# A change to a kernel

A Trainium2 kernel in Tile. Each change is traced through the code before it is run; then its result is given, and at the end why.

## The inputs

From the reference program:

~~~python
D_MODEL = 1024
BATCH = 1
SEQ = 512
DEPTH = 2
CHUNK = 64
N_A = max(1, DEPTH // 2)
N_B = DEPTH - N_A
GDN_HEADS = 8
GDN_HEAD_DIM = 128
GDN_WIDTH = GDN_HEADS * GDN_HEAD_DIM
CONV_WIDTH = 4
SB_HEADS = 16
SB_HEAD_DIM = 64
SB_WIDTH = SB_HEADS * SB_HEAD_DIM
Q_BLOCK = 128
EPS = 1e-6
DEPTH_2 = 1
ATT_HEADS = 16
ATT_KV_HEADS = 2
ATT_HEAD_DIM = 64
WINDOW = 128
ROPE_DIM = ATT_HEAD_DIM // 4
ROPE_THETA = 500000.0
ML_HEADS = 8
ML_QK_DIM = 64
ML_V_DIM = 128
ML_CHUNK = 64
GATE_CAP = 15.0
PEER_HEADS = 8
PEER_KEY_DIM = 128
N_KEYS = 128
N_EXPERTS = N_KEYS * N_KEYS
PEER_TOPK = 16
PEER_TOKEN_BLOCK = 128
ATT_Q_W = ATT_HEADS * ATT_HEAD_DIM
ATT_KV_W = ATT_KV_HEADS * ATT_HEAD_DIM
ML_QK_W = ML_HEADS * ML_QK_DIM
ML_V_W = ML_HEADS * ML_V_DIM
IN_SPLITS = (ATT_Q_W, ATT_KV_W, ATT_KV_W, ML_QK_W, ML_QK_W, ML_V_W, ML_HEADS, ML_HEADS, ML_V_W, D_MODEL, D_MODEL)
IN_WIDTH = ATT_Q_W + 2 * ATT_KV_W + 2 * ML_QK_W + 2 * ML_V_W + 2 * ML_HEADS + 2 * D_MODEL
def setup_inputs(seed=0):
    out = dict(first_inputs(seed))
    for name, value in second_inputs(seed + 1).items():
        if name != "x":
            out[name + "_2"] = value
    return out
def setup_inputs(seed=0):
    import zlib
    import numpy as np
    out = dict(_drawn_inputs(seed))
    spreads = {}
    factors = {'norm_g': 3.134,
     'o_gain_a': 4.105,
     'kv_norm_g': 5.047,
     'b_ada_kv': 3.674,
     'k_gain': 8.0,
     'q_gain_b': 8.0,
     'ml_i_bias_2': 64.0,
     'q_norm_gain_2': 37.782,
     'k_norm_gain_2': 33.661,
     'attn_sinks_2': 64.0,
     'ml_out_norm_gain_2': 30.4,
     'norm1_gain_2': 2.878,
     'norm2_gain_2': 8.0}
    for name, (base, spread) in spreads.items():
        noise = np.random.default_rng([zlib.crc32(name.encode()), seed]).standard_normal(out[name].shape)
        drawn = base * np.exp(spread * noise) if base else spread * noise
        out[name] = __import__('jax').numpy.asarray(drawn.astype(out[name].dtype))
    for name, factor in factors.items():
        out[name] = (out[name] * factor).astype(out[name].dtype)
    return out
~~~

## The kernel

This version passes the check below. Parts that the changes do not touch are left out, as marked.

~~~python
# ... lines 1 to 5 stand in the diff
from concourse import mybir
from concourse._compat import with_exitstack
F32 = mybir.dt.float32
F32R = mybir.dt.float32r
I32 = mybir.dt.int32
U32 = mybir.dt.uint32
BF16 = mybir.dt.bfloat16
AF = mybir.ActivationFunctionType
ALU = mybir.AluOpType
AX = mybir.AxisListType
P = 128
T = 512
D = 1024
KC = D // P
NT = T // P
# ... lines 21 to 25 left out
class Net:
    def __init__(self, ctx, tc, a, dump=None):
        self.ctx, self.tc, self.nc, self.a = ctx, tc, tc.nc, a
        self._dump = dump
        self.const = ctx.enter_context(tc.tile_pool(name="const", bufs=1))
        self.xp = ctx.enter_context(tc.tile_pool(name="xp", bufs=1))
        self.psst = ExitStack()
        self.ps = self.psst.enter_context(tc.tile_pool(name="ps", bufs=2, space=bass.MemoryType.PSUM))
        self.uid = 0
        self.rms, self.spare = None, []
        self.wstack = ExitStack()
        ctx.callback(self.wstack.close)
        self.ring(2, 3, 2)
    def dump(self, name, ap):
        if self._dump and name in self._dump:
            self.nc.sync.dma_start(self._dump[name], ap)
    def ring(self, blocks, raw, split, part=KC):
# ... lines 43 to 46 left out
        self.ws = self.wstack.enter_context(self.tc.tile_pool(name=f"ws{self.uid}", bufs=split, side="right"))
    def pj(self):
        if self.spare:
            tag = self.spare.pop(0)
            if tag != "pj":
                return self.pg(tag)
        self.uid += 1
        return self.ps.tile([P, 512], F32, tag="pj", name=f"pj{self.uid}")
    def psum(self, stack, **bufs):
        self.uid += 1
        self.pp = stack.enter_context(self.tc.tile_pool(name=f"pp{self.uid}", bufs=1, space=bass.MemoryType.PSUM))
        self.pbufs = bufs
        self.tag = next(iter(bufs))
    def pg(self, tag=None):
        self.uid += 1
        tag = tag or self.tag
        return self.pp.tile([P, 512], F32, tag=tag, name=f"{tag}{self.uid}", bufs=self.pbufs[tag])
# ... lines 64 to 75 left out
    def split(self, h, l, src, ea=None, eb=None):
        nc = self.nc
        if ea is None:
            nc.scalar.activation(h, src, AF.Copy)
        else:
            ea.tensor_copy(h, src)
        return (eb or nc.vector).tensor_tensor(l, src, h.bitcast(F32), op=ALU.subtract)
    def mm3(self, out, lh, ll, rh, rl, start, stop):
        mm = self.nc.tensor.matmul
        mm(out, lh, rh, start=start, stop=False)
        mm(out, lh, rl, start=False, stop=False)
        mm(out, ll, rh, start=False, stop=stop)
    def colsum(self, out, sq, n, first=True, last=True):
        for i in range(NT):
            self.nc.tensor.matmul(out[:, i:i + 1], sq[:, i * P:(i + 1) * P], self.ones[:, :1], start=first and i == 0,
                                  stop=last, skip_group_check=True)
    def rsqrt(self, pool, src, shape, scale, name, bufs=None):
        nc = self.nc
        n = math.prod(shape)
        v = pool.tile([P, n], F32, tag=f"rv{n}", name=f"rv_{name}", **({} if bufs is None else {"bufs": bufs}))
        nc.vector.tensor_scalar(v, src, scale, EPS, op0=ALU.mult, op1=ALU.add)
        nc.gpsimd.tensor_tensor(v, v, self.mhalf[:, :n], op=ALU.pow)
        return v
    def rows_of(self, cols, psum=None):
        p = self.pg(psum)
        for i in range(NT):
            self.nc.tensor.transpose(p[:, i * P:(i + 1) * P], cols[:, i:i + 1].to_broadcast([P, P]), self.ident)
        return p
# ... lines 104 to 109 left out
        self.ident, self.ones, sel = self.load_const(const, ("id", "one", "sel"))
# ... lines 111 to 123 left out
        t = tp.tile([P, D], F32, tag="ada", name="c_tanh")
        nc.scalar.activation(t, c, AF.Tanh, scale=0.5)
# ... lines 126 to 128 left out
    def ada(self, pool, w, j, bias, out, off=False):
        nc = self.nc
        self.uid += 1
        raw = pool.tile([P, D], F32, tag="ada", name=f"ada{self.uid}")
        nc.sync.dma_start(raw, w[j])
        if not off:
            return lambda: nc.vector.tensor_tensor_reduce(raw, raw, self.c_rep, 1.0, bias, ALU.mult, ALU.add, out)
        def two():
            nc.gpsimd.tensor_tensor(raw, raw, self.c_rep, op=ALU.mult)
            nc.scalar.activation(raw, raw, AF.Copy, accum_out=out)
            nc.vector.tensor_tensor(out, out, bias, op=ALU.add)
        return two
    def rstd(self, pool, xT, name, psum=None):
        nc = self.nc
        v, self.rms = self.rms, None
        if v is None:
            sums = [None, None]
            for k in range(KC):
                sq = pool.tile([P, T], F32, tag="sq", name=f"sq_{name}{k}", bufs=KC if name == "l0" else 3)
                sums[k % 2] = self.square(xT[:, k], sq, sums[k % 2], nc.gpsimd if k % 2 else nc.vector)
            v = self.mean(sums, name)
        return self.rows_of(v, psum)
    def square(self, x, sq, before, eng):
        self.nc.scalar.activation(sq, x, AF.Square)
        if before is not None:
            eng.tensor_tensor(sq, sq, before, op=ALU.add)
        return sq
    def mean(self, sq, name):
        p = self.pj()
        for n, s in enumerate(sq):
            self.colsum(p, s, 1, n == 0, n == len(sq) - 1)
        return self.rsqrt(self.const, p[:, :NT], [NT], 1.0 / D, name)
    def modnorm(self, pool, xT, r, scale, shift, H, L, name, tag="n", bufs=None):
        for k in range(KC):
            self.modnorm_block(pool, xT, r, scale, shift, H, L, name, k, tag, bufs)
    def modnorm_block(self, pool, xT, r, scale, shift, H, L, name, k, tag="n", bufs=None):
        nc = self.nc
        n = pool.tile([P, T], F32, tag=tag, name=f"n_{name}{k}", **({} if bufs is None else {"bufs": bufs}))
        if shift is None:
            nc.vector.scalar_tensor_tensor(n, xT[:, k], scale[:, k:k + 1], r, op0=ALU.mult, op1=ALU.mult)
        else:
# ... lines 170 to 175 stand in the diff
        raws = []
        for j in range(n):
            raw = self.wr.tile([P, KC, P], F32, tag="raw", name=f"wr{self.uid}_{j}")
            nc.sync.dma_start(raw[:, ks], w[j0 + j][:, ks])
            raws.append(raw)
        parts = {}
        def at(k):
            f = k // self.part
            if f not in parts:
                fs = slice(max(f * self.part, ks.start), min((f + 1) * self.part, ks.stop))
                wh = self.ws.tile([P, self.blocks, self.part, P], F32R, tag="wh", name=f"wh{self.uid}")
                wl = self.ws.tile([P, self.blocks, self.part, P], F32R, tag="wl", name=f"wl{self.uid}")
                o = slice(fs.start - f * self.part, fs.stop - f * self.part)
                for j, raw in enumerate(raws):
                    self.split(wh[:, j, o], wl[:, j, o], raw[:, fs], eb=nc.gpsimd if self.uid % 9 else nc.vector)
                parts[f] = wh, wl
            wh, wl = parts[f]
# ... lines 193 to 198 stand in the diff
            at = self.wtile(w, j0 + g, n, ks)
            if self.part == KC:
                for k in range(ks.start, ks.stop):
                    at(k)
            for j in range(n):
                p = self.pj()
# ... lines 205 to 211 stand in the diff
            n = min(2, nblk - g)
            at = self.wtile(w, j0 + g, n)
            for i2 in range(0, NT, 2):
                p = self.pj()[:, :2 * n * P].rearrange("p (i c) -> p i c", i=2)
                for i in range(2):
                    tt = slice((i2 + i) * P, (i2 + i + 1) * P)
                    for k in range(KC):
                        self.mm3(p[:, i].rearrange("p (j c) -> p j c", j=n), H[:, k, tt], L[:, k, tt], *at(k), k == 0, k == KC - 1)
                cb(g, n, i2, p)
    def proj_small(self, w16, act, cb):
        H, L = act
        p = self.pg()
        for i in range(NT):
            for k in range(KC):
                self.mm3(p[:, i * 16:(i + 1) * 16], H[:, k, i * P:(i + 1) * P], L[:, k, i * P:(i + 1) * P],
# ... lines 227 to 232 stand in the diff
            src = x_in(j) if first else held.pop(j)
            out = x_out[:, j] if last else src
            if gate is None:
                nc.vector.tensor_tensor(out, src, p, op=ALU.add)
            else:
                nc.vector.scalar_tensor_tensor(out, p, gate[:, j:j + 1], src, op0=ALU.mult, op1=ALU.add)
            held[j] = out
# ... lines 240 to 246 stand in the diff
def _layout_cols(widths):
    o = 0
    for name, w in widths:
        COLS[name] = (o, w)
        o += w
    return o
_layout_cols([("norm_g", 16), ("b_ada", 48), ("kv_norm_g", 8), ("b_ada_kv", 16),
              ("conv_w", 96), ("o_gain", 1), ("k_gain", 1), ("q_gain", 1),
              ("norm1", 8), ("qn", 64), ("kn", 64), ("ml_gain", 8), ("norm2", 8),
              ("alog", 1), ("dtb", 1), ("mib", 1), ("mfb", 1), ("sink", 16), ("invf", 8)])
# ... lines 257 to 267 stand in the diff
        H_, DH = 8, 128
        self.mods = self.const.tile([P, 64], F32, name="mods")
        m = lambda o, n=8: self.mods[:, o:o + n]
# ... lines 271 to 277 stand in the diff
            ac = st.enter_context(tc.tile_pool(name="g_adac", bufs=1))
            hH = hp.tile([P, KC, T], F32R, tag="hH", name="hH")
            hL = hp.tile([P, KC, T], F32R, tag="hL", name="hL")
            act = (hH, hL)
            w = a["w_in_a"]
            rts = ExitStack()
            rt = rts.enter_context(tc.tile_pool(name="g_rt", bufs=1))
            with tc.tile_pool(name="g_t", bufs=2) as tmp, tc.tile_pool(name="g_ada0", bufs=self.A0) as ap0:
                xT = self.xtile("x0")
                self.ada_setup(ac, ap)
# ... lines 288 to 297 stand in the diff
                    if k % 2 == 0:
                        for cb, (p, raw) in first.items():
                            nc.sync.dma_start(raw[:, k:k + 2], w[cb][:, k:k + 2])
                        if k == 0:
                            nc.sync.dma_start(w16[0], a["w16_a"])
                            self.split(w16[1], w16[2], w16[0])
                    for j in (8 + k, k):
                        self.ada(ap0, a["w_ada"][0], j, self.col("b_ada", j, 1), self.mod0[:, j:j + 1], j in self.OFF)()
                    nc.vector.scalar_tensor_tensor(sc[:, k:k + 1], self.mod0[:, 8 + k:9 + k], 1.0, self.col("norm_g", k, 1),
                                                   op0=ALU.add, op1=ALU.mult)
                    self.modnorm_block(tmp, xT, r, sc, self.mod0[:, :8], hH, hL, "l0", k)
                    for cb, (p, raw) in first.items():
                        if k % 2 == 0:
                            parts[cb] = [tmp.tile([P, 2, P], F32R, tag=f"w0{s}", name=f"w0{s}{cb}_{k}", bufs=self.WB) for s in "hl"]
                            self.split(*parts[cb], raw[:, k:k + 2], eb=nc.gpsimd)
                        wh, wl = parts[cb]
# ... lines 314 to 320 stand in the diff
            pb, pa = pba[0:8], pba[32:40]
            G, beta, beg, kd, t1, t2, rm = (rt.tile([8, T], F32, name=f"r_{n}") for n in ("G", "beta", "beg", "kd", "t1", "t2", "rm"))
            dtb = self.col("dtb")[:8]
            nea = rw.tile([8, 1], F32, name="nea")
            nc.scalar.activation(nea, self.col("alog")[:8], AF.Exp)
            nc.scalar.activation(t1, pa, AF.Abs, bias=dtb)
            nc.scalar.activation(t1, t1, AF.Exp, scale=-1.0)
# ... lines 328 to 336 left out
            nc.vector.tensor_tensor(kd.rearrange("p (n c) -> p n c", c=64), Gc[:, :, 63:64].to_broadcast([8, 8, 64]), Gc,
                                    op=ALU.subtract)
            nc.scalar.activation(kd, kd, AF.Exp)
            nc.scalar.activation(beta, pb, AF.Tanh, scale=0.5)
            nc.vector.tensor_scalar(beta, beta, 0.5, 0.5, op0=ALU.mult, op1=ALU.add)
            nc.vector.tensor_tensor(beg, beta, t2, op=ALU.mult)
            pc = self.pg("n")
            for q, rr in enumerate((G, beta, beg, kd)):
                for i in range(NT):
                    nc.tensor.transpose(pc[:, (q * NT + i) * 8:(q * NT + i + 1) * 8], rr[:, i * P:(i + 1) * P], self.ident[:8, :8])
            gcol = rw.tile([P, 4, NT, 8], F32, name="gcol")
            nc.vector.tensor_copy(gcol, pc[:, :4 * NT * 8].rearrange("p (q i h) -> p q i h", q=4, i=NT))
            rr = rw.tile([P, T], F32R, name="rr")
            nc.vector.memset(rr.bitcast(F32), 0.0)
            self.split(rr[0:8], rr[32:40], G)
            self.split(rr[64:72], rr[96:104], beta)
            rts.close()
            self.hs = st.enter_context(tc.tile_pool(name="g_hs", bufs=1))
            hd = st.enter_context(tc.tile_pool(name="g_hd", bufs=1))
# ... lines 356 to 361 left out
            def conv(cb, p):
                t = hd.tile([P, T], F32, tag="y", name=f"y{cb}", bufs=self.YB)
                cw = lambda j: cwh[:, j * 24 + cb:j * 24 + cb + 1]
                nc.scalar.activation(t, p, AF.Identity, scale=cw(3))
                for s in (1, 2, 3):
                    nc.vector.scalar_tensor_tensor(t[:, s:], p[:, :T - s], cw(3 - s), t[:, s:], op0=ALU.mult, op1=ALU.add)
                th = hd.tile([P, T], F32, tag="th", name=f"th{cb}", bufs=2)
                nc.scalar.activation(th, t, AF.Tanh)
                nc.vector.scalar_tensor_tensor(t, th, 1.0, t, op0=ALU.add, op1=ALU.mult)
                y[cb] = t
            def silu_z(cb, p):
                t = hd.tile([P, T], F32, tag="z", name=f"z{cb}", bufs=4)
                nc.scalar.activation(t, p, AF.Tanh, scale=0.5)
                nc.vector.scalar_tensor_tensor(t, t, 1.0, p, op0=ALU.add, op1=ALU.mult)
                y[24 + cb] = t
            late = [(w_, j0 + j, bias[:, j:j + 1], o[:, j:j + 1]) for w_, j0, n, bias, o in (
                (a["w_ada"][0], 16, 8, self.col("b_ada", 16, 8), self.mod0[:, 16:24]),
                (a["w_ada_kv"], 0, 16, self.col("b_ada_kv"), self.modk),
                (a["w_ada"][1], 0, 24, self.col("b_ada", 24, 24), self.mod1)) for j in range(n)]
            came = [self.ada(ap, *late.pop(0)) for _ in range(2)]
            owed = [0.0]
            def aside(ins):
                owed[0] += self.RATE
                if owed[0] < 1:
                    return
                owed[0] -= 1
                if came:
                    with tc.issue_after(ins.ins):
                        came.pop(0)()
# ... lines 391 to 430 stand in the diff
    def rep(self, j, rr):
# ... lines 432 to 445 stand in the diff
        sq = new("sq", [T], 2)
        pk = self.pg()
        for i in range(NT):
            nc.tensor.transpose(pk[:, i * P:(i + 1) * P], k[:, i * P:(i + 1) * P], self.ident)
        for i in range(NT):
            tt = slice(i * P, (i + 1) * P)
            nc.scalar.activation(sq[:, tt], pk[:, tt], AF.Square, accum_out=ss[:, i:i + 1])
        nc.vector.tensor_scalar(ss, ss, EPS, None, op0=ALU.add)
# ... lines 454 to 480 stand in the diff
                tt = slice((i2 + i) * P, (i2 + i + 1) * P)
                for j, x in enumerate((kb, q)):
# ... lines 483 to 511 stand in the diff
            if lv > 1:
                pW = self.pg()
                for i in range(NT):
                    nc.tensor.transpose(pW[:, i * P:(i + 1) * P], X[:, i], self.ident)
                XT = new(f"XT{v}", [NT, P])
                nc.scalar.copy(XT, v4(pW))
            pY = self.pg()
            for i in range(NT):
# ... lines 520 to 544 stand in the diff
            pr, qr = slice(b * 64, b * 64 + 64), slice(64 - b * 64, 128 - b * 64)
            R, pS = ps[:, b * 256:b * 256 + P], ps[:, b * 256 + P:b * 256 + 256]
            if S is not None:
# ... lines 548 to 553 stand in the diff
                if S is None:
                    nc.vector.tensor_copy(S2, pS)
# ... lines 556 to 563 stand in the diff
            nc.scalar.activation(u[:, i], o[:, i], AF.Square, accum_out=ss[:, i:i + 1])
        for _ in range(2):
            nc.vector.tensor_tensor(ss, ss, rq, op=ALU.mult)
# ... lines 567 to 575 stand in the diff
        nc = self.nc
        xs = {}
        def cb(g, n, i2, p):
            w = 2 * n
            x = pool.tile([P, T], F32, tag="nsq", name=f"nsq_{name}{g}_{i2}", bufs=3)[:, :w * 128]
            x = x.rearrange("p (i a b) -> p i a b", i=2, b=64)
            pv = p.rearrange("p i (a b) -> p i a b", b=64)
            nc.scalar.activation(x, pv, AF.Square)
            ss = pool.tile([P, 2, w], F32, tag=f"nss{w}", name=f"nss_{name}{g}_{i2}")
            nc.vector.tensor_reduce(ss, x, axis=AX.X, op=ALU.add)
            r = self.rsqrt(pool, ss.rearrange("p i a -> p (i a)"), [2 * w], 1.0 / 64, f"{name}{g}_{i2}")
            r = r.rearrange("p (i a) -> p i a", i=2).unsqueeze(3).to_broadcast([P, 2, w, 64])
            nc.vector.tensor_tensor(x, pv, r, op=ALU.mult)
            if after is not None:
                after(x, i2)
            xs[i2] = x
            if i2 < NT - 2:
                return
            for j in range(n):
                for which in (0, 1)[:1 if swap is None else 2]:
                    pT = self.pg(self.TT)
                    for t2 in range(0, NT, 2):
                        src = xs[t2][:, :, 2 * j:2 * j + 2]
                        if which:
                            sw = pool.tile([P, 2, 2, 64], F32, tag="nsw", name=f"nsw_{name}{g}_{t2}")
                            for e in range(2):
                                nc.gpsimd.tensor_copy(sw[:, :, e], src[:, :, 1 - e])
                            src = sw
                        for i in range(2):
                            t0 = (t2 + i) * P
                            nc.tensor.transpose(pT[:, t0:t0 + P], src[:, i].rearrange("p a b -> p (a b)"), self.ident)
                    nc.scalar.activation(swap if which else out(g + j), pT, AF.Copy, scale=gain)
        return cb
    def sb(self, x1):
        nc, tc, a = self.nc, self.tc, self.a
        with ExitStack() as st:
            self.ring(2, self.R1, *self.S1)
            self.psum(st, l=6)
            self.TT = "l"
            hp = st.enter_context(tc.tile_pool(name="s_h", bufs=1))
            kv = st.enter_context(tc.tile_pool(name="s_kv", bufs=1))
            wk = st.enter_context(tc.tile_pool(name="s_wk", bufs=2))
            big = lambda tag, name: hp.tile([P, KC, T], F32R, tag=tag, name=name)
            kH, kL, hH, hL = big("kH", "kH"), big("kL", "kL"), big("hH1", "hH1"), big("hL1", "hL1")
# ... lines 620 to 637 left out
            oH, oL = big("kH", "oH1"), big("kL", "oL1")
            z = {}
            def silu_z(j, p):
                t = z[j] = wk.tile([P, T], F32, tag="z1", name=f"z1_{j}", bufs=3)
                nc.vector.tensor_scalar(t, p, -80.0, None, op0=ALU.max)
                nc.scalar.activation(t, t, AF.Exp, scale=-1.0)
                nc.scalar.activation(t, t, AF.Ln, bias=1.0)
                nc.scalar.activation(t, t, AF.Exp, scale=-1.0)
                nc.vector.tensor_tensor(t, t, p, op=ALU.mult)
# ... lines 647 to 661 left out
    def sb_pair(self, wk, j, kT, qT, v, idr, sbm, nui, nones):
        nc = self.nc
        mm = nc.tensor.matmul
# ... lines 665 to 677 left out
        new = lambda tag, n, dt=F32, bufs=1: wk.tile([P, bank[n].shape[1]], dt, tag=tag, name=f"{tag}_{n}_{j}", bufs=bufs)
# ... lines 679 to 705 left out
class Second(Sb):
# ... lines 707 to 734 left out
    def rope(self, pool, cos, sin, gain, w):
        nc = self.nc
        def after(x, i2):
# ... lines 738 to 742 left out
            x1, x2 = x[:, :, :, 0:8], x[:, :, :, 8:16]
# ... lines 744 to 748 left out
    def window_pair(self, wk, j, qT, kTx, v, wmask, idr, aH, aL):
        nc = self.nc
        mm = nc.tensor.matmul
# ... lines 752 to 754 left out
        for t2 in range(0, NT, 2):
# ... lines 756 to 758 left out
            for e in range(2):
                L = self.pg("l").rearrange("p (i s) -> p i s", i=2)
# ... lines 761 to 802 left out
    def gate_rows(self, rows, rw, tmp, act):
# ... lines 804 to 822 left out
        nc.scalar.activation(t, t, AF.Exp, scale=-1.0)
# ... lines 824 to 842 left out
        bc = lambda ap: ap.unsqueeze(2).to_broadcast([8, 8, 64])
        nc.vector.tensor_tensor(ch(M), ch(M), bc(mp), op=ALU.max)
        wi, ws = row("wi"), row("ws")
        nc.vector.tensor_tensor(ch(wi), bc(mp), ch(M), op=ALU.subtract)
        nc.scalar.activation(wi, wi, AF.Exp)
        nc.vector.tensor_tensor(ch(ws), ch(av), bc(ml), op=ALU.subtract)
        nc.scalar.activation(ws, ws, AF.Exp)
        nc.vector.tensor_tensor(b, b, M, op=ALU.add)
        nc.scalar.activation(b, b, AF.Exp, scale=-2.0)
# ... lines 852 to 857 left out
        gcol = rw.tile([P, 3, NT, 8], F32, name="mcol")
        nc.vector.tensor_copy(gcol, pc[:, :3 * NT * 8].rearrange("p (q i h) -> p q i h", q=3, i=NT))
        rr = rw.tile([P, T], F32R, name="mrr")
# ... lines 861 to 867 left out
    def mlstm_pair(self, wk, j, qT, kT, mv, gcol, rr, selp, dcm, mo, hH, hL):
        nc = self.nc
        mm = nc.tensor.matmul
        v4 = lambda t: t.rearrange("p (i c) -> p i c", i=NT)
        new = lambda tag, shape, bufs=2: wk.tile([P] + shape, F32, tag=tag, name=f"{tag}_{j}", bufs=bufs)
# ... lines 873 to 884 left out
        kw = new("mkw", [NT, 2, 64])
# ... lines 886 to 903 left out
        at = lambda i, e: num[(2 * i + e) // 3][:, (2 * i + e) % 3]
# ... lines 905 to 948 left out
    def second(self, x):
        nc, tc, a = self.nc, self.tc, self.a
        w = a["w_in"]
        with ExitStack() as st:
            hp = st.enter_context(tc.tile_pool(name="c_h", bufs=1))
            ct = st.enter_context(tc.tile_pool(name="c_c", bufs=1))
            big = lambda tag, name, dt=F32R: hp.tile([P, KC, T], dt, tag=tag, name=name)
            hH, hL = big("hH2", "hH2"), big("hL2", "hL2")
# ... lines 957 to 960 left out
            rw = st.enter_context(tc.tile_pool(name="m_rw", bufs=1))
# ... lines 962 to 970 left out
            with ExitStack() as s1:
                self.TT = "t"
                self.psum(s1, l=3, x=1, t=1, pt=1)
                wk = s1.enter_context(tc.tile_pool(name="c_wk", bufs=2))
                c1 = s1.enter_context(tc.tile_pool(name="c_c1", bufs=1))
# ... lines 976 to 997 left out
                def gates(c0, out, todo, n):
                    def gate(j, p):
# ... lines 1000 to 1002 left out
                    if n:
                        j0 = todo[0]
# ... lines 1005 to 1007 left out
                for j2 in range(0, 8, 2):
# ... lines 1009 to 1012 left out
                    if j2 == 2:
                        gcol, rr, selp = self.gate_rows(mix, rw, c1, act)
# ... lines 1015 to 1017 left out
            with ExitStack() as s2:
# ... lines 1019 to 1021 left out
                wk = s2.enter_context(tc.tile_pool(name="m_wk", bufs=2))
# ... lines 1023 to 1033 left out
                    g[j] = gp.tile([P, T], F32, tag="gate", name=f"gate{j}")
# ... lines 1035 to 1058 left out
class Peer(Second):
    NH, K = 8, 16
# ... lines 1061 to 1066 left out
    def peer(self, x, out, dense, sparse):
        nc, tc, a = self.nc, self.tc, self.a
        NH, K = self.NH, self.K
# ... lines 1070 to 1072 left out
        with ExitStack() as st:
# ... lines 1074 to 1078 left out
            s1 = ExitStack()
# ... lines 1080 to 1090 left out
            qT = s1.enter_context(tc.tile_pool(name="p_q", bufs=1)).tile([P, NH, T], F32, name="pqT")
            with tc.tile_pool(name="p_t", bufs=2) as tmp:
# ... lines 1093 to 1105 left out
            wk = s1.enter_context(tc.tile_pool(name="p_wk", bufs=1))
# ... lines 1107 to 1109 left out
            def fill(share):
# ... lines 1111 to 1124 left out
            gate, d1, d2 = self.peer_pick(wk, i0, qT, keys, small)
# ... lines 1126 to 1133 left out
            G = []
            for i in dense:
                gate, d1, d2 = self.peer_pick(wk, i, qT, keys, small)
# ... lines 1137 to 1144 left out
            self.combine(st, x, dense, i0, G, out, wait)
# ... lines 1146 to 1153 left out
    def peer_pick(self, wk, i, qT, keys, small):
        nc = self.nc
        NH, K = self.NH, self.K
        new = lambda tag, shape, dt=F32, bufs=1: wk.tile([P] + shape, dt, tag=tag, name=f"{tag}_{i}", bufs=bufs)
        ts, ti = new("ts", [NH, 2, K], bufs=2), new("ti", [NH, 2, K], U32)
        for h4 in range(0, NH, 4):
            for p in range(2):
                pr = slice(p * 64, p * 64 + 64)
                ps = self.pg("s")
# ... lines 1163 to 1179 left out
        gate = new("gate", [NH, K], bufs=2)
# ... lines 1181 to 1183 left out
        nc.vector.tensor_reduce(sm, gate, axis=AX.X, op=ALU.add)
        nc.vector.reciprocal(sm, sm)
        nc.vector.tensor_tensor(gate, gate, sm.unsqueeze(2).to_broadcast([P, NH, K]), op=ALU.mult)
# ... lines 1187 to 1250 left out
        for _ in range(n):
# ... lines 1252 to 1272 left out
        return h, l, self.split(h, l, raw, eb=eb)
    def activations(self, j, N, eb):
        wh, wl, ins = self.table("down", j, eb)
        pa = self.pj()[:, :N]
        for k in range(KC):
            ks = slice(k * P, (k + 1) * P)
# ... lines 1279 to 1282 left out
    def combine(self, st, x, dense, i0, G, out, wait):
        nc, tc = self.nc, self.tc
        mm = nc.tensor.matmul
        JG, TG, ND = self.JG, self.TG, len(dense)
        N = ND * P
        wk = st.enter_context(tc.tile_pool(name="p_k", bufs=2))
        more = st.enter_context(tc.tile_pool(name="p_raw2", bufs=3, reuse_waits="tile"))
        banks = lambda name, bufs: st.enter_context(
            tc.tile_pool(name=name, bufs=bufs, space=bass.MemoryType.PSUM, reuse_waits="tile"))
# ... lines 1292 to 1302 left out
        done = 0
        rest = len(self.gs)
        v = lambda t: t.rearrange("p (z g t) -> p z g t", z=ND, t=TG)
        for j in range(P):
# ... lines 1307 to 1325 left out
            done = (j + 1) * rest // P
# ... lines 1327 to 1341 left out
def consts():
# ... lines 1343 to 1346 left out
    B = []
# ... lines 1348 to 1368 left out
def columns(i):
# ... lines 1370 to 1379 left out
    parts = [col(i["norm_g"]), col(i["b_ada"]), col(i["kv_norm_g"]), col(i["b_ada_kv"]),
# ... lines 1381 to 1385 left out
    return np.ascontiguousarray(np.concatenate(parts, axis=1))
# ... lines 1387 to 1399 left out
    A = {"consts": consts(), "cols": columns(i), "xT": np.ascontiguousarray(i["x"][0].T), "c": i["c"]}
# ... lines 1401 to 1404 left out
        A[n] = blocks(i[n][0])
# ... lines 1406 to 1409 left out
        A[n] = blocks(i[n + "_2"][0])
# ... lines 1411 to 1430 left out
~~~

## The check

Each version is built for the chip and then run in the instruction-level simulator with its race detector on. The run must end, and the outputs must be finite and agree with the reference within bounds. A version can fail by a data race, a semaphore race, a deadlock, NaN or inf, wrong values, a read of memory that it has not written, or a refusal by the build. The simulator fills memory that was never written with NaN and refuses most reads of bytes that still belong to an earlier tile. Tile gives a tile its slot at its first write; tiles of one tag take their slots in the order in which the code first writes them, while other ready work may be reordered; a deadlock over slots is found when the kernel is built.

## Change 1, to the kernel above

~~~diff
--- before.py
+++ after.py
@@ -1,5 +1,5 @@
 import math
-from contextlib import ExitStack
+from contextlib import ExitStack, contextmanager
 import numpy as np
 import concourse.bass as bass
 import concourse.tile as tile
@@ -170,6 +170,18 @@
             nc.vector.tensor_tensor(n, xT[:, k], r, op=ALU.mult)
             nc.scalar.activation(n, n, AF.Identity, scale=scale[:, k:k + 1], bias=shift[:, k:k + 1])
         self.split(H[:, k], L[:, k], n, eb=nc.gpsimd if k % 2 else nc.vector)
+    @contextmanager
+    def in_order(self):
+        tc, bb = self.tc, self.nc.cur_bb.bb
+        n = len(bb.instructions)
+        yield
+        last = None
+        for i in list(bb.instructions)[n:]:
+            if i.engine == mybir.EngineType.PE:
+                if last is not None:
+                    tc.add_manual_dep(i, last.name, mybir.DependencyInfo(
+                        mybir.DependencyClass.NoSync, mybir.DependencyReason.DATA), reason="in_order")
+                last = i
     def wtile(self, w, j0, n=2, ks=slice(0, KC)):
         nc = self.nc
         self.uid += 1
@@ -193,6 +205,9 @@
             return wh[:, :n, k % self.part], wl[:, :n, k % self.part]
         return at
     def proj_T(self, w, j0, nblk, act, cb, ks=slice(0, KC)):
+        for _ in self.proj_steps(w, j0, nblk, act, cb, ks):
+            pass
+    def proj_steps(self, w, j0, nblk, act, cb, ks=slice(0, KC)):
         H, L = act
         for g in range(0, nblk, self.blocks):
             n = min(self.blocks, nblk - g)
@@ -205,7 +220,9 @@
                 for k in range(ks.start, ks.stop):
                     wh, wl = at(k)
                     self.mm3(p, wh[:, j], wl[:, j], H[:, k], L[:, k], k == ks.start, k == ks.stop - 1)
-                cb(g + j, p)
+                    if k == ks.stop - 1:
+                        cb(g + j, p)
+                    yield
     def proj_tok(self, w, j0, nblk, act, cb):
         H, L = act
         for g in range(0, nblk, 2):
@@ -227,6 +244,9 @@
                          w16[0][:, k], w16[1][:, k], k == 0, k == KC - 1)
         cb(p[:, :NT * 16].rearrange("p (i c) -> p i c", i=NT))
     def residual(self, w, act, gate, x_in, x_out, scratch=None, parts=(slice(0, KC),)):
+        for _ in self.residual_steps(w, act, gate, x_in, x_out, scratch, parts):
+            pass
+    def residual_steps(self, w, act, gate, x_in, x_out, scratch=None, parts=(slice(0, KC),)):
         nc = self.nc
         held = {}
         def cb(j, p, first, last):
@@ -240,7 +260,7 @@
             if last:
                 held["sq"] = self.square(out, src if scratch is None else scratch(j), held.get("sq"), nc.vector)
         for ks in parts:
-            self.proj_T(w, 0, KC, act, lambda j, p: cb(j, p, ks is parts[0], ks is parts[-1]), ks=ks)
+            yield from self.proj_steps(w, 0, KC, act, lambda j, p, ks=ks: cb(j, p, ks is parts[0], ks is parts[-1]), ks=ks)
         self.uid += 1
         self.rms = self.mean([held["sq"]], f"x{self.uid}")
 COLS = {}
@@ -257,11 +277,12 @@
 class Gdn(Net):
     SPARE_SB, SPARE_2, SPARE_P = "pj pj l l", "pj pj l l", "pj pj s s"
     RAW, SB_, PART = 3, 3, 2
-    FIRST, OFF, A0, WB, SPARE_0, SQ = (0, 8, 16), (), 12, 6, "v0", 8
+    FIRST, OFF, A0, WB = (0, 8, 16, 1, 9), (), 10, 10
     SP = 5
     YB = 8
     EARLY_A, EARLY_OUT = (slice(0, 7), slice(7, 8)), (slice(0, 6), slice(6, 8))
-    RATE, LV = 1.0, 100
+    RATE = 1.0
+    FILL, PREP = 2.0, 1.0
     S1, S2, S3, R1 = (3, 4), (6, 2), (3, 4), 3
     def gdn(self):
         nc, tc, a = self.nc, self.tc, self.a
@@ -271,7 +292,7 @@
         self.mod0, self.mod1, self.modk = m(0, 24), m(24, 24), m(48, 16)
         with ExitStack() as st:
             self.ring(1, self.RAW, self.SB_, self.PART)
-            self.psum(st, n=2, v0=1, v1=1, s0=1, s1=1)
+            self.psum(st, n=6)
             hp = st.enter_context(tc.tile_pool(name="g_h", bufs=1))
             rw = st.enter_context(tc.tile_pool(name="g_rows", bufs=1))
             ap = st.enter_context(tc.tile_pool(name="g_ada", bufs=2))
@@ -288,10 +309,10 @@
                 for k in range(KC):
                     (nc.sync if k % 2 else nc.scalar).dma_start(xT[:, k], a["xT"][k * P:(k + 1) * P, :])
                 first = {cb: (p, tmp.tile([P, KC, P], F32, name=f"w0_{cb}", bufs=1)) for cb, p in zip(
-                    self.FIRST, (self.pj(), self.pj(), self.pg("s0"), self.pg("v0"), self.pg("v1")))}
+                    self.FIRST, (self.pj(), self.pj(), self.pg("n"), self.pg("n"), self.pg("n")))}
                 w16 = [tmp.tile([P, KC, 40], dt, name=f"w16{n}", bufs=1) for n, dt in (("", F32), ("h", F32R), ("l", F32R))]
                 r = self.rstd(tmp, xT, "l0", psum="n")
-                pba = self.pg("s1")
+                pba = self.pg("n")
                 sc = rw.tile([P, KC], F32, name="sc0")
                 parts = {}
                 for k in range(KC):
@@ -314,7 +335,6 @@
                         self.mm3(p, wh[:, k % 2], wl[:, k % 2], hH[:, k], hL[:, k], k == 0, k == KC - 1)
                     self.mm3(pba[:40], w16[1][:, k], w16[2][:, k], hH[:, k], hL[:, k], k == 0, k == KC - 1)
                 first = {cb: p for cb, (p, _) in first.items()}
-            self.spare = self.SPARE_0.split()
             dcm, strm, *lvs, lv0t = self.load_const(rw, ("dcm", "str", "lv0", "lv1", "lv2", "lv3", "lv4", "lv5", "lv0t"))
             self.masks = dcm, strm, lvs, lv0t
             oT = self.xtile("oT")
@@ -391,40 +411,101 @@
                 if late:
                     came.append(self.ada(ap, *late.pop(0), True))
             self.aside = aside
-            def project(h):
-                for cb in range(h, 32, 8):
-                    done = (lambda j, p: conv(cb, p)) if cb < 24 else lambda j, p: silu_z(h, p)
+            def project(*cbs):
+                for cb in cbs:
+                    done = (lambda j, p, cb=cb: conv(cb, p)) if cb < 24 else lambda j, p, cb=cb: silu_z(cb - 24, p)
                     if cb in first:
                         done(0, first[cb])
                     else:
-                        self.proj_T(w, cb, 1, act, done)
-            project(0)
-            for h in range(H_):
-                self.gdn_head(hd, h, y.pop(h), y.pop(8 + h), y.pop(16 + h), y.pop(24 + h), gcol, rr, oT)
-                if h + 1 < H_:
-                    project(h + 1)
-            self.dump("oT", oT)
-            while late or came:
-                if came:
-                    came.pop(0)()
-                if late:
-                    came.append(self.ada(ap, *late.pop(0), len(late) % self.LV != 0))
-            oH = hp.tile([P, KC, T], F32R, tag="hH", name="oH")
-            oL = hp.tile([P, KC, T], F32R, tag="hL", name="oL")
-            for k in range(KC):
-                self.split(oH[:, k], oL[:, k], oT[:, k])
-            x1 = {}
+                        yield from self.proj_steps(w, cb, 1, act, done)
             def x_in(j):
                 t = hd.tile([P, T], F32, tag="y", name=f"xi{j}", bufs=self.YB) if j < self.YB else \
                     hd.tile([P, T], F32, tag="z", name=f"xi{j}", bufs=4)
                 nc.scalar.dma_start(t, a["xT"][j * P:(j + 1) * P, :])
                 return t
+            x1, heads, o_ = {}, {}, {}
             class Out:
                 def __getitem__(_, at):
                     if not x1:
                         x1[0] = self.xtile("x1")
                     return x1[0][at]
-            self.residual(a["w_out_a"], (oH, oL), self.mod0[:, 16:24], x_in, Out(), parts=self.EARLY_A)
+            def prep(h):
+                t = heads[h] = {}
+                return self.gdn_prep(hd, h, t, *(y.pop(n + h) for n in (0, 8, 16)), gcol, rr)
+            def split_o(*ks):
+                if not o_:
+                    o_["H"] = hp.tile([P, KC, T], F32R, tag="hH", name="oH")
+                    o_["L"] = hp.tile([P, KC, T], F32R, tag="hL", name="oL")
+                for k in ks:
+                    self.split(o_["H"][:, k], o_["L"][:, k], oT[:, k])
+            def tail(h):
+                yield from self.gdn_tail(h, heads.pop(h), y.pop(24 + h), oT)
+                if h + 2 >= H_:
+                    split_o(h)
+            def run(gen, n=10 ** 6):
+                for _ in range(n):
+                    if next(gen, self) is self:
+                        break
+            def weave(main, fill, n, skip=0):
+                main, owed, at = list(main), 0.0, 0
+                while main:
+                    for g in list(main):
+                        if next(g, self) is self:
+                            main.remove(g)
+                            continue
+                        at += 1
+                        if at > skip:
+                            owed += n
+                            run(fill, int(owed))
+                            owed -= int(owed)
+            def both(*gens):
+                gens = list(gens)
+                while gens:
+                    for g in list(gens):
+                        if next(g, self) is self:
+                            gens.remove(g)
+                        else:
+                            yield
+            with self.in_order():
+                run(project(0, 8, 16, 1, 9))
+                f = project(17, 24)
+                weave([prep(0)], f, 2)
+                run(f)
+                f = project(25)
+                weave([prep(1)], f, 1)
+                run(f)
+                tails = []
+                for h in range(0, H_, 2):
+                    last = h + 2 == H_
+                    if last:
+                        split_o(*range(h - 2))
+                        fill = self.residual_steps(a["w_out_a"], (o_["H"], o_["L"]), self.mod0[:, 16:24],
+                                                   x_in, Out(), parts=self.EARLY_A)
+                    else:
+                        fill = project(8 + h + 2, h + 2, 16 + h + 2, 8 + h + 3, h + 3, 16 + h + 3)
+                    weave([*tails, *(self.gdn_inverse(hd, h + e, heads[h + e]) for e in range(2))],
+                          fill, *((0.8, 10) if last else (self.FILL, 0)))
+                    rec = [self.gdn_recur(h + e, heads[h + e]) for e in range(2)]
+                    tails = [tail(h + e) for e in range(2)]
+                    if last:
+                        weave(rec, fill, 0.5)
+                        while late or came:
+                            if came:
+                                came.pop(0)()
+                            if late:
+                                came.append(self.ada(ap, *late.pop(0), True))
+                        for g in tails:
+                            run(g, 1)
+                        run(fill, 12)
+                        weave(tails, fill, 0)
+                        run(fill)
+                    else:
+                        run(fill)
+                        fill = both(prep(h + 2), prep(h + 3), project(24 + h + 2, 24 + h + 3))
+                        weave(rec, fill, self.PREP)
+                        run(fill)
+                        for g in tails:
+                            run(g, 1)
             x1 = x1[0]
             self.dump("x1", x1)
         return x1
@@ -432,14 +513,15 @@
         p = self.pg()
         self.nc.tensor.matmul(p, self.selr[:, j:j + 1].to_broadcast([P, P]), rr, start=True, stop=True)
         return p
-    def gdn_head(self, hd, h, q, k, v, z, gcol, rows, oT):
+    def gdn_tiles(self, hd, h):
+        new = lambda tag, shape, bufs=1: hd.tile([P] + shape, F32, tag=tag, name=f"{tag}{h}", bufs=bufs)
+        late = lambda tag, shape, bufs=1: self.hs.tile([P] + shape, F32, tag=tag, name=f"{tag}{h}", bufs=bufs)
+        return new, late, lambda t: t.rearrange("p (i c) -> p i c", i=NT)
+    def gdn_prep(self, hd, h, t, q, k, v, gcol, rows):
         nc = self.nc
         dcm, strm, lvs, lv0t = self.masks
         mm = nc.tensor.matmul
-        self.tag = "n"
-        new = lambda tag, shape, bufs=1: hd.tile([P] + shape, F32, tag=tag, name=f"{tag}{h}", bufs=bufs)
-        late = lambda tag, shape, bufs=1: self.hs.tile([P] + shape, F32, tag=tag, name=f"{tag}{h}", bufs=bufs)
-        v4 = lambda t: t.rearrange("p (i c) -> p i c", i=NT)
+        new, late, v4 = self.gdn_tiles(hd, h)
         cols = late("cols", [4, NT], 4)
         rk, bk, kwc, rq = (cols[:, n] for n in range(4))
         ss = new("kss", [NT], 2)
@@ -454,27 +536,42 @@
         nc.vector.reciprocal(rk, ss)
         nc.vector.tensor_tensor(cols[:, 1:3], gcol[:, 1:3, :, h], rk.unsqueeze(1).to_broadcast([P, 2, NT]), op=ALU.mult)
         nc.gpsimd.tensor_tensor(rk, ss, self.mhalf[:, :NT], op=ALU.pow)
-        kw, kd, vb = new("kw", [NT, P], 2), late("kd", [NT, P], 2), new("vb", [NT, P], 2)
-        for o, c in ((kw, kwc), (kd, gcol[:, 3, :, h])):
-            for i in range(NT):
-                nc.scalar.activation(o[:, i], pk[:, i * P:(i + 1) * P], AF.Copy, scale=c[:, i:i + 1])
-        kb = new("kb", [T])
-        nc.vector.tensor_tensor(kb, k, self.rows_of(bk), op=ALU.mult)
+        kw, kd, vb = new("kw", [NT, P], 2), late("kd", [NT, P], 4), new("vb", [NT, P], 2)
+        nc.vector.tensor_tensor(kw, v4(pk), kwc.unsqueeze(2).to_broadcast([P, NT, P]), op=ALU.mult)
+        for i in range(NT):
+            nc.scalar.activation(kd[:, i], pk[:, i * P:(i + 1) * P], AF.Copy, scale=gcol[:, 3, i, h:h + 1])
         sq = new("sq", [T], 2)
         nc.scalar.activation(sq, q, AF.Square)
+        yield
         p = self.pg()
-        self.colsum(p, sq, 1)
-        r = self.rsqrt(hd, p[:, :NT], [NT], 1.0, f"q{h}", bufs=2)
-        nc.vector.tensor_scalar(rq, r, DH_SCALE, None, op0=ALU.mult)
+        for i in range(NT):
+            nc.tensor.transpose(p[:, i * P:(i + 1) * P], v[:, i * P:(i + 1) * P], self.ident)
+        nc.vector.tensor_tensor(rk, rk, gcol[:, 1, :, h], op=ALU.mult)
+        nc.vector.tensor_tensor(vb, v4(p), rk.unsqueeze(2).to_broadcast([P, NT, P]), op=ALU.mult)
+        yield
         pG = self.rep(h, rows)
-        eg = new("eg", [T])
+        eg = new("eg", [T], 2)
         nc.scalar.activation(eg, pG, AF.Exp)
-        A, B = late("A", [NT, P], 3), new("B", [NT, P], 2)
+        A, B = late("A", [NT, P], 4), new("B", [NT, P], 2)
         for i in range(NT):
             nc.vector.scalar_tensor_tensor(A[:, i], pG[:, i * P:(i + 1) * P], gcol[:, 0, i, h:h + 1], dcm,
                                            op0=ALU.subtract, op1=ALU.add)
         nc.scalar.activation(A, A, AF.Exp)
         nc.gpsimd.tensor_tensor(B, A, strm.unsqueeze(1).to_broadcast([P, NT, P]), op=ALU.mult)
+        WQ = late("WQ", [NT, 2, 2, 64], 4)
+        c4 = lambda ap: ap.rearrange("p (i b c) -> p i b c", i=NT, b=2)
+        for b in range(2):
+            nc.gpsimd.tensor_tensor(WQ[:, :, b, 1 - b], c4(q)[:, :, b], c4(eg)[:, :, b], op=ALU.mult)
+        gl = late("gl", [8], 4)
+        nc.gpsimd.tensor_copy(gl, eg.rearrange("p (n c) -> p n c", c=64)[:, :, 63])
+        yield
+        p = self.pg()
+        self.colsum(p, sq, 1)
+        r = self.rsqrt(hd, p[:, :NT], [NT], 1.0, f"q{h}", bufs=2)
+        nc.vector.tensor_scalar(rq, r, DH_SCALE, None, op0=ALU.mult)
+        kb = new("kb", [T], 2)
+        nc.vector.tensor_tensor(kb, k, self.rows_of(bk), op=ALU.mult)
+        yield
         for i2 in range(0, NT, 2):
             p = self.pg().rearrange("p (i a c) -> p i a c", i=2, a=2)
             for i in range(2):
@@ -483,29 +580,29 @@
                     mm(p[:, i, j], k[:, tt], x[:, tt], start=True, stop=True)
             for a, x in enumerate((B, A)):
                 nc.vector.tensor_tensor(x[:, i2:i2 + 2], p[:, :, a], x[:, i2:i2 + 2], op=ALU.mult)
-        WQ = late("WQ", [NT, 2, 2, 64], 2)
-        c4 = lambda ap: ap.rearrange("p (i b c) -> p i b c", i=NT, b=2)
-        for b in range(2):
-            nc.gpsimd.tensor_tensor(WQ[:, :, b, 1 - b], c4(q)[:, :, b], c4(eg)[:, :, b], op=ALU.mult)
-        gl = late("gl", [8], 2)
-        nc.gpsimd.tensor_copy(gl, eg.rearrange("p (n c) -> p n c", c=64)[:, :, 63])
-        p = self.pg()
-        for i in range(NT):
-            nc.tensor.transpose(p[:, i * P:(i + 1) * P], v[:, i * P:(i + 1) * P], self.ident)
-        nc.vector.tensor_tensor(rk, rk, gcol[:, 1, :, h], op=ALU.mult)
-        nc.vector.tensor_tensor(vb, v4(p), rk.unsqueeze(2).to_broadcast([P, NT, P]), op=ALU.mult)
+            yield
         p = self.pg()
         for i in range(NT):
             nc.tensor.transpose(p[:, i * P:(i + 1) * P], B[:, i], self.ident)
         Ls = new("Ls", [NT, P], 2)
         nc.scalar.copy(Ls, v4(p))
-        self.tag = v = f"v{h % 2}"
+        v = f"v{h % 2}"
         bc = lambda ap: ap.unsqueeze(1).to_broadcast([P, NT, P])
         X, XT = new(f"X{v}", [NT, P], 2), new(f"XT{v}", [NT, P])
         nc.gpsimd.tensor_tensor(X, B, bc(lv0t), op=ALU.mult)
         nc.gpsimd.tensor_tensor(XT, Ls, bc(lvs[0]), op=ALU.mult)
         nc.vector.tensor_tensor(X, bc(self.ident), X, op=ALU.subtract)
         nc.vector.tensor_tensor(XT, bc(self.ident), XT, op=ALU.subtract)
+        t.update(A=A, X=X, XT=XT, Ls=Ls, vb=vb, kw=kw, kd=kd, WQ=WQ, gl=gl, rq=rq, c4=c4)
+        yield
+    def gdn_inverse(self, hd, h, t):
+        nc = self.nc
+        mm = nc.tensor.matmul
+        lvs = self.masks[2]
+        new, late, v4 = self.gdn_tiles(hd, h)
+        v = f"v{h % 2}"
+        bc = lambda ap: ap.unsqueeze(1).to_broadcast([P, NT, P])
+        X, XT, Ls, WQ = t["X"], t["XT"], t["Ls"], t["WQ"]
         for lv in range(1, 6):
             Lm = new(f"Lm{v}", [NT, P])
             nc.gpsimd.tensor_tensor(Lm, Ls, bc(lvs[lv]), op=ALU.mult)
@@ -520,25 +617,33 @@
                 mm(pY[:, i * P:(i + 1) * P], Lm[:, i], X[:, i], start=True, stop=True)
             Y = new(f"Y{v}", [NT, P])
             nc.scalar.copy(Y, v4(pY))
+            yield
             pZ = self.pg()
             for i in range(NT):
                 mm(pZ[:, i * P:(i + 1) * P], XT[:, i], Y[:, i], start=True, stop=True)
             X2 = new(f"X{v}", [NT, P], 2)
             self.aside(nc.vector.tensor_tensor(X2, X, v4(pZ), op=ALU.subtract))
             X = X2
-        u = late("u", [NT, P], 2)
+            yield
         p = self.pg()
         for i in range(NT):
-            mm(p[:, i * P:(i + 1) * P], X[:, i], vb[:, i], start=True, stop=True)
-        nc.scalar.copy(u, v4(p))
+            mm(p[:, i * P:(i + 1) * P], t["kw"][:, i], X[:, i], start=True, stop=True)
+        for b in range(2):
+            nc.scalar.copy(WQ[:, :, b, b], t["c4"](p)[:, :, b])
+        u = t["u"] = late("u", [NT, P], 2)
         p = self.pg()
         for i in range(NT):
-            mm(p[:, i * P:(i + 1) * P], kw[:, i], X[:, i], start=True, stop=True)
-        for b in range(2):
-            nc.scalar.copy(WQ[:, :, b, b], c4(p)[:, :, b])
-        o = late("ot", [NT, P], 2)
+            mm(p[:, i * P:(i + 1) * P], X[:, i], t["vb"][:, i], start=True, stop=True)
+        nc.scalar.copy(u, v4(p))
+        o = t["o"] = late("ot", [NT, P], 2)
         nc.gpsimd.memset(o[:64, 0], 0.0)
-        ps = self.pg(f"s{h % 2}")
+        yield
+    def gdn_recur(self, h, t):
+        nc = self.nc
+        mm = nc.tensor.matmul
+        late = self.gdn_tiles(None, h)[1]
+        WQ, kd, gl, u, o = (t[n] for n in ("WQ", "kd", "gl", "u", "o"))
+        ps = t["ps"] = self.pg()
         S = None
         for c in range(T // 64):
             i, b = divmod(c, 2)
@@ -548,6 +653,7 @@
                 mm(R, WQ[:, i, b].rearrange("p a c -> p (a c)"), S, start=True, stop=True, skip_group_check=True)
                 nc.vector.tensor_tensor(u[pr, i], u[pr, i], R[pr], op=ALU.subtract)
                 nc.scalar.copy(o[pr, i], R[qr])
+                yield
             if c < T // 64 - 1:
                 mm(pS, kd[pr, i], u[pr, i], start=True, stop=True, skip_group_check=True)
                 S2 = late(f"S{h % 2}", [P], 2)
@@ -556,8 +662,13 @@
                 else:
                     nc.vector.scalar_tensor_tensor(S2, S, gl[:, c:c + 1], pS, op0=ALU.mult, op1=ALU.add)
                 S = S2
+                yield
+    def gdn_tail(self, h, t, z, oT):
+        nc = self.nc
+        _, late, v4 = self.gdn_tiles(None, h)
+        A, u, o, ps, rq = (t[n] for n in ("A", "u", "o", "ps", "rq"))
         for i in range(NT):
-            mm(ps[:, i * P:(i + 1) * P], A[:, i], u[:, i], start=True, stop=True, skip_group_check=True)
+            nc.tensor.matmul(ps[:, i * P:(i + 1) * P], A[:, i], u[:, i], start=True, stop=True, skip_group_check=True)
         nc.vector.tensor_tensor(o, o, v4(ps), op=ALU.add)
         ss = late("ss", [NT], 2)
         for i in range(NT):
@@ -567,9 +678,13 @@
         r = self.rsqrt(self.hs, ss, [NT], 1.0 / 128, f"o{h}", bufs=2)
         nc.vector.tensor_tensor(r, r, rq, op=ALU.mult)
         nc.gpsimd.tensor_tensor(o, o, r.unsqueeze(2).to_broadcast([P, NT, P]), op=ALU.mult)
+        yield
+        for _ in range(2):
+            yield
         for i in range(NT):
             nc.tensor.transpose(ps[:, i * P:(i + 1) * P], o[:, i], self.ident)
         self.aside(nc.vector.scalar_tensor_tensor(oT[:, h], ps, self.ogh, z, op0=ALU.mult, op1=ALU.mult))
+        yield
 DH_SCALE = float(128 ** -0.5)
 class Sb(Gdn):
     def headnorm(self, pool, name, gain, out, after=None, swap=None):
~~~

### Trace

1. The hunks in order:
   - Import of `contextmanager`.
   - `in_order`: NoSync edges between PE instructions in code order.
   - `proj_T` and `residual` become generators `proj_steps` and `residual_steps`, yielding after each k.
   - Constants: `FIRST` has five blocks, `A0` 12 to 10, `WB` 6 to 10, `SPARE_0` dropped, `FILL` and `PREP` added.
   - PSUM tags n=2, v0, v1, s0, s1 become n=6.
   - `project`, `prep`, `split_o`, `tail`, `run`, `weave`, `both` replace the serial head loop.
   - `gdn_head` is cut into `gdn_prep`, `gdn_inverse`, `gdn_recur`, `gdn_tail`. Tags `kd`, `A`, `WQ`, `gl` get 4 slots; `eg` and `kb` get 2.

2. PSUM space. "ps" holds tag `pj` with 2 banks, and `psum(st, n=6)` holds 6. The sum is 8 banks of 2 KiB, the full count that the Trainium skill gives in "PSUM — Partial Sum Buffer". Before, 2+2+1+1+1+1 was also 8. It fits.

3. Do the opening tiles exhaust tag n? Blocks 16, 1 and 9 take three, `r` one and `pba` one: five. `pc` comes sixth, after `pba` and `r` can be released. `mean` takes a third `pj`, but it is written before the two `pj` of blocks 0 and 8, and a slot goes with the first write. No cycle arises there.

4. Can tag n deadlock in the loop? `gdn_recur` takes one `ps` per head, so two banks stay held through the next pair's inverse phase, until the tails transpose into `ps` and read it. The inverses use pW, pY, pZ and p, each read right after its matmuls, so four banks serve two heads. In the recurrence phase two `ps` and the transients of two preps share six. Slots come from a free pool, so a held `ps` does not block the others, and the PE edges follow code order, the same way as first writes. Nothing printed closes a cycle.

5. Slots of SBUF tags.
   - `y` has 8: heads 0 and 1 use six, and `prep` reads them all before `project(10, 2, 18, 11, 3, 19)` writes six more.
   - `z` has 4: blocks 24 and 25 wait for tails 0 and 1, and blocks 26 and 27 arrive during that recurrence, so four are live.
   - `ot` has 2: head 2's `memset` comes at the eleventh step of `gdn_inverse`, while tail 0's transposes come at the third round of that weave.
   - `u` has 2: its last read is in tail step 1, run before the next weave.
   - `XTv0` has 1: `prep(2)` follows `gdn_inverse(0)`.
   
   All of these go in code order without a hold.

6. SBUF growth in the head pools: `kd` 4 KiB, `A` 2, `WQ` 8, `eg` 2, `kb` 2, roughly 18 KiB with small ones. The total cannot be formed, because pool lines are left out. For the opening scope, two more `w0_` tiles add 8 KiB, `A0` gives 8 KiB back, and `WB` adds 8 KiB.

7. `kw` is now one VectorE multiply of `v4(pk)` by a broadcast SBUF column: one PSUM input, which is legal. `gl`, `WQ` and `B` on GpSimd touch SBUF only. `WQ[:, :, b, b]` is written in `gdn_inverse` and `WQ[:, :, b, 1 - b]` in `gdn_prep`, so the whole tile is filled before `gdn_recur` reads it.

8. The gate of the output projection: `self.mod0[:, 16:24]` comes from the first 8 entries of `late`. Each pair's inverses call `aside` 10 times, so three pairs give 30 calls before h=6. Those eight columns exist when `cb` reads them.

9. Who writes `oH` and `oL`? Before, a loop over all of `range(KC)` split `oT` into them. Now only two places call `split_o`:
   - `split_o(*range(h - 2))` under `last`;
   - `if h + 2 >= H_: split_o(h)` in `tail`.
   
   With `H_` = 8, `last` holds at h=6, so the first call is `range(4)`: blocks 0, 1, 2, 3. By then tails 0 to 3 have written `oT`, so these reads are sound.

10. The second call, by head: tail(3) 5 >= 8 is false; tail(4) 6 >= 8 is false; tail(5) 7 >= 8 is false; tail(6) 8 >= 8 is true; tail(7) is true. So blocks 6 and 7 are split there. Are 4 and 5 split elsewhere? Tails 4 and 5 run inside the h=6 weave and write `oT[:, 4]` and `oT[:, 5]`, but no printed line splits them. `x_in`, `Out` and `residual_steps` do not write `oH`. Blocks 4 and 5 are never written.

11. Are they read? `residual_steps` gets `(o_["H"], o_["L"])`, and the printed `EARLY_A` is `(slice(0, 7), slice(7, 8))`. For output block 0, k runs 0 to 6 and `mm3` reads `H[:, k]` and `L[:, k]`. In the h=6 weave the mains yield about 11 steps per inverse and 3 per tail, 28 in all; past the skip of 10, 0.8 each gives about 14 fill steps. The fifth step reads k=4 and the sixth k=5. Any other partition of 0 to 7 would read them too.

12. What lies in those bytes? `oH` has tag "hH" in pool `g_h` with bufs=1, the slot that the first `hH` filled. `split_o(0..3)` gives `oH` that slot, so columns of blocks 4 and 5 still hold the normalised input of the earlier tile; the same holds for `oL`. The simulator refuses a read of such bytes.

13. Also, `k = 6` falls in the first part. The seventh fill step reads `oH[:, 6]` inside the h=6 weave, while `split_o(6)` is emitted only in the later `weave(tails, fill, 0)`. With the printed `EARLY_A` this is a second read ahead of its write; a subclass's left-out lines could change the partition, but not step 10.

14. Weighing: steps 2 to 5 show no deadlock and no bank shortage; the space of step 6 stays open but moderate. The missing split of heads 4 and 5 is certain on every schedule, since no instruction writes those blocks. The forecast is a refused read of bytes of `oH` that still belong to `hH`, at the output projection's k=4, ahead of any comparison of values.

Verdict before the run: it reads memory that it has not written, or goes out of bounds (chance of passing: 3 in 100).

### Result

The version read memory that it had not written, or went out of bounds.

~~~text
RuntimeError: Attempt to read data for sbuf tensor oH_4025 (id: 773) accessed memory that's potentially conflicting with
  - hH_106 (line 300, id: 13)
~~~

## Trying a fix

Steps 10 to 12 find this fault: `oH_4025` is read where `hH_106` still owns blocks 4 and 5. A repair must split both in tails 4 and 5. Step 13 names the second early read, block 6, so `EARLY_A` must end its first part at 6.

~~~diff
--- before.py
+++ after.py
@@ -281,5 +281,5 @@
     SP = 5
     YB = 8
-    EARLY_A, EARLY_OUT = (slice(0, 7), slice(7, 8)), (slice(0, 6), slice(6, 8))
+    EARLY_A, EARLY_OUT = (slice(0, 6), slice(6, 8)), (slice(0, 6), slice(6, 8))
     RATE = 1.0
     FILL, PREP = 2.0, 1.0
@@ -441,5 +441,5 @@
             def tail(h):
                 yield from self.gdn_tail(h, heads.pop(h), y.pop(24 + h), oT)
-                if h + 2 >= H_:
+                if h + 4 >= H_:
                     split_o(h)
             def run(gen, n=10 ** 6):
~~~

Tails 4 and 5 end in round four of the last pair's first weave, after one fill step, so blocks 4 and 5 precede their reads. Before tails 6 and 7 end, the fill makes 14 + 14 + 12 = 40 steps; the first part now has 8 * 6 = 48, none reading block 6 or 7. No tile is added. Unseen pool totals, a subclass override of `EARLY_A` or a slot cycle remain the risks, and weigh less than the evidence for success. Chance of passing: 86 in 100.

The patched version passed the check.

The pass confirms the two edits together; `EARLY_A` was not tested alone, and the patched version was not run on a chip. It cures the fault and keeps the weave, but block 6 of the projection moves to its second part. "must end its first part at 6" is too strong: `slice(0, 5)` gives 8 * 5 = 40 steps, also enough. Likewise, "must split both in tails 4 and 5" names one place; any split between those tails' writes of `oT` and the reads would serve.

## Why change 1 failed

The rule, from the code and the message: a tile that takes over a slot owns only the bytes it has written; the rest still belong to the earlier tile. Before the change, one loop over `range(KC)` split all of `oT` into `oH` and `oL` before `residual` began. By the code a chip would be harmed too (not run): heads 4 and 5 would be replaced by the old normalised input.

The trace in hindsight. The forecast was right. Step 10 decided it by evaluating the condition for tails 3 to 7; steps 11 and 12 followed the unwritten blocks to the read and the shared slot. Step 13's second early read follows from the printed `EARLY_A`; the patched version no longer has it, though no run showed it alone. Step 6 could not form the space total because pool lines are left out, and step 13 allowed for an unseen override. That a simulated read was reached closes the build doubts of steps 2, 4 and 6: banks, slot deadlock and space.

To carry over. When one loop that fills a whole tile is replaced by calls spread over pipeline stages, list the indices that each call writes, check that their union covers every index that is read, and check that each is issued before the first interleaved read of that index.
